# Splitting the turn of expert 1's rows into two halves and moving the destination sums from expert 0 to expert 1

A Trainium2 kernel in raw Bass, reviewed for correctness before it was run.

## The reference

~~~python
import math
import jax, jax.numpy as jnp
from jax import lax
import numpy as np
D_MODEL = 1024
BATCH = 1
SEQ = 512
DEPTH = 2
DEC_BATCH = 8
DEC_SEQ = 1
PAST_LEN = 4096
PAGE_SIZE = 128
N_MIXERS = 2
N_A_LAYERS = (DEPTH + 1) // 2
N_B_LAYERS = DEPTH // 2
D_CONV = D_MODEL
CONV_A_W = 3
D_RNN = D_MODEL
N_RG_BLOCKS = 8
RG_BLOCK = D_RNN // N_RG_BLOCKS
CONV_B_W = 4
RG_C = 8.0
N_GROUPS = 4
EXP_PER_GROUP = 8
N_EXPERTS = N_GROUPS * EXP_PER_GROUP
TOP_K = 2
D_EXPERT = 512
MOE_BLOCK = 128
ALPHA = (2.0 * DEPTH) ** 0.25
BETA = (8.0 * DEPTH) ** -0.25
LN_EPS = 1e-5
kernel_name = "hybrid_shortconv_rglru_hmoe_step"
def layer_norm(x, g, b):
    xf = x.astype(jnp.float32)
    mu = jnp.mean(xf, axis=-1, keepdims=True)
    var = jnp.mean(jnp.square(xf - mu), axis=-1, keepdims=True)
    y = (xf - mu) * lax.rsqrt(var + LN_EPS)
    return (y * g.astype(jnp.float32) + b.astype(jnp.float32)).astype(x.dtype)
def causal_dwconv(u, buf, w):
    width = w.shape[0]
    s = u.shape[1]
    full = jnp.concatenate([buf.astype(u.dtype), u], axis=1)
    out = full[:, 0:s] * w[0]
    for k in range(1, width):
        out = out + full[:, k:k + s] * w[k]
    return out, full[:, s:]
def short_conv_mixer(x, buf, w_in, conv_w, w_out):
    bcx = jnp.einsum('bsd,de->bse', x, w_in)
    gb, gc, xh = jnp.split(bcx, 3, axis=-1)
    conv, new_buf = causal_dwconv(gc * xh, buf, conv_w)
    y = jnp.einsum('bsc,cd->bsd', gb * conv, w_out)
    return y, new_buf
def block_diag(x, w, bias):
    b, s, _ = x.shape
    xb = x.reshape(b, s, N_RG_BLOCKS, RG_BLOCK)
    y = jnp.einsum('bsnk,nkj->bsnj', xb, w).reshape(b, s, D_RNN)
    return y + bias
def rglru(x, h0, ga_w, ga_b, gx_w, gx_b, lam):
    r = jax.nn.sigmoid(block_diag(x, ga_w, ga_b).astype(jnp.float32))
    i = jax.nn.sigmoid(block_diag(x, gx_w, gx_b).astype(jnp.float32))
    log_a = -RG_C * r * jax.nn.softplus(-lam.astype(jnp.float32))
    a = jnp.exp(log_a)
    mult = jnp.sqrt(-jnp.expm1(2.0 * log_a))
    bterm = mult * (i * x.astype(jnp.float32))
    bterm = bterm.at[:, 0].add(a[:, 0] * h0.astype(jnp.float32))
    def combine(left, right):
        a1, b1 = left
        a2, b2 = right
        return a1 * a2, a2 * b1 + b2
    _, h = lax.associative_scan(combine, (a, bterm), axis=1)
    return h.astype(x.dtype), h[:, -1].astype(h0.dtype)
def rglru_mixer(x, conv_buf, h0, w_in, conv_w, conv_b, ga_w, ga_b, gx_w, gx_b, lam, w_out):
    gx = jnp.einsum('bsd,de->bse', x, w_in)
    gate, xr = jnp.split(gx, 2, axis=-1)
    xc, new_buf = causal_dwconv(xr, conv_buf, conv_w)
    xc = xc + conv_b
    h, h_last = rglru(xc, h0, ga_w, ga_b, gx_w, gx_b, lam)
    y = jnp.einsum('bsc,cd->bsd', jax.nn.gelu(gate, approximate=True) * h, w_out)
    return y, new_buf, h_last
def hier_moe(x, w_group, w_expert, w_gate, w_up, w_down):
    bsz, s, d = x.shape
    t = bsz * s
    x2 = x.reshape(t, d)
    gp = jax.nn.softmax((x2 @ w_group).astype(jnp.float32), axis=-1)
    g = jnp.argmax(gp, axis=-1).astype(jnp.int32)
    gw = jnp.max(gp, axis=-1)
    el = (x2 @ w_expert).astype(jnp.float32).reshape(t, N_GROUPS, EXP_PER_GROUP)
    el = jnp.take_along_axis(el, g[:, None, None], axis=1)[:, 0]
    ep = jax.nn.softmax(el, axis=-1)
    vals, idx = lax.top_k(ep, TOP_K)
    vals = vals / jnp.sum(vals, axis=-1, keepdims=True)
    wts = gw[:, None] * vals
    eid = (g[:, None] * EXP_PER_GROUP + idx).reshape(-1).astype(jnp.int32)
    tok = jnp.repeat(jnp.arange(t, dtype=jnp.int32), TOP_K)
    wa = wts.reshape(-1)
    n_assign = t * TOP_K
    order = jnp.argsort(eid)
    eid_s, tok_s, w_s = eid[order], tok[order], wa[order]
    counts = jnp.zeros((N_EXPERTS,), jnp.int32).at[eid].add(1)
    starts = jnp.cumsum(counts) - counts
    pcounts = (counts + MOE_BLOCK - 1) // MOE_BLOCK * MOE_BLOCK
    pend = jnp.cumsum(pcounts)
    pstarts = pend - pcounts
    dest = pstarts[eid_s] + (jnp.arange(n_assign, dtype=jnp.int32) - starts[eid_s])
    n_blk = (n_assign + N_EXPERTS * (MOE_BLOCK - 1) + MOE_BLOCK - 1) // MOE_BLOCK
    p_rows = n_blk * MOE_BLOCK
    row_tok = jnp.full((p_rows,), t, jnp.int32).at[dest].set(tok_s)
    x_pad = jnp.concatenate([x2, jnp.zeros((1, d), x2.dtype)], axis=0)
    xs = x_pad[row_tok].reshape(n_blk, MOE_BLOCK, d)
    blk_e = jnp.clip(jnp.searchsorted(pend, jnp.arange(n_blk, dtype=jnp.int32) * MOE_BLOCK, side='right'),
                     0, N_EXPERTS - 1).astype(jnp.int32)
    def expert_block(args):
        xb, e = args
        hmid = jax.nn.silu(xb @ w_gate[e]) * (xb @ w_up[e])
        return hmid @ w_down[e]
    out = lax.map(expert_block, (xs, blk_e)).reshape(p_rows, d)
    y_rows = out[dest] * w_s[:, None].astype(out.dtype)
    y = jax.ops.segment_sum(y_rows, tok_s, num_segments=t)
    return y.reshape(bsz, s, d)
def setup_inputs(seed: int = 0) -> dict:
    key = jax.random.key(seed)
    ks = iter(jax.random.split(key, 40))
    f32 = jnp.float32
    def nrm(shape, scale):
        return jax.random.normal(next(ks), shape, f32) * scale
    x_prompt = nrm((BATCH, SEQ, D_MODEL), 1.0)
    x_sample = nrm((DEC_BATCH, DEC_SEQ, D_MODEL), 1.0)
    state_conv_a = nrm((N_A_LAYERS, DEC_BATCH, CONV_A_W - 1, D_CONV), 1.0)
    state_conv_b = nrm((N_B_LAYERS, DEC_BATCH, CONV_B_W - 1, D_RNN), 1.0)
    state_h = nrm((N_B_LAYERS, DEC_BATCH, D_RNN), 0.5)
    a_w_in = nrm((N_A_LAYERS, D_MODEL, 3 * D_CONV), D_MODEL ** -0.5)
    a_conv_w = nrm((N_A_LAYERS, CONV_A_W, D_CONV), CONV_A_W ** -0.5)
    a_w_out = nrm((N_A_LAYERS, D_CONV, D_MODEL), D_CONV ** -0.5 * BETA)
    b_w_in = nrm((N_B_LAYERS, D_MODEL, 2 * D_RNN), D_MODEL ** -0.5)
    b_conv_w = nrm((N_B_LAYERS, CONV_B_W, D_RNN), CONV_B_W ** -0.5)
    b_conv_b = nrm((N_B_LAYERS, D_RNN), 0.01)
    b_gate_a_w = nrm((N_B_LAYERS, N_RG_BLOCKS, RG_BLOCK, RG_BLOCK), RG_BLOCK ** -0.5)
    b_gate_a_b = nrm((N_B_LAYERS, D_RNN), 0.01)
    b_gate_x_w = nrm((N_B_LAYERS, N_RG_BLOCKS, RG_BLOCK, RG_BLOCK), RG_BLOCK ** -0.5)
    b_gate_x_b = nrm((N_B_LAYERS, D_RNN), 0.01)
    a_c = jax.random.uniform(next(ks), (N_B_LAYERS, D_RNN), f32, 0.9, 0.999)
    a_base = a_c ** (1.0 / RG_C)
    b_lambda = jnp.log(a_base) - jnp.log1p(-a_base)
    b_w_out = nrm((N_B_LAYERS, D_RNN, D_MODEL), D_RNN ** -0.5 * BETA)
    ln1_g = 1.0 + nrm((DEPTH, D_MODEL), 0.02)
    ln1_b = nrm((DEPTH, D_MODEL), 0.02)
    ln2_g = 1.0 + nrm((DEPTH, D_MODEL), 0.02)
    ln2_b = nrm((DEPTH, D_MODEL), 0.02)
    moe_w_group = nrm((DEPTH, D_MODEL, N_GROUPS), D_MODEL ** -0.5)
    moe_w_expert = nrm((DEPTH, D_MODEL, N_EXPERTS), D_MODEL ** -0.5)
    moe_w_gate = nrm((DEPTH, N_EXPERTS, D_MODEL, D_EXPERT), D_MODEL ** -0.5)
    moe_w_up = nrm((DEPTH, N_EXPERTS, D_MODEL, D_EXPERT), D_MODEL ** -0.5)
    moe_w_down = nrm((DEPTH, N_EXPERTS, D_EXPERT, D_MODEL), D_EXPERT ** -0.5 * BETA)
    return {
        "x_prompt": x_prompt, "x_sample": x_sample,
        "state_conv_a": state_conv_a, "state_conv_b": state_conv_b, "state_h": state_h,
        "a_w_in": a_w_in, "a_conv_w": a_conv_w, "a_w_out": a_w_out,
        "b_w_in": b_w_in, "b_conv_w": b_conv_w, "b_conv_b": b_conv_b,
        "b_gate_a_w": b_gate_a_w, "b_gate_a_b": b_gate_a_b,
        "b_gate_x_w": b_gate_x_w, "b_gate_x_b": b_gate_x_b,
        "b_lambda": b_lambda, "b_w_out": b_w_out,
        "ln1_g": ln1_g, "ln1_b": ln1_b, "ln2_g": ln2_g, "ln2_b": ln2_b,
        "moe_w_group": moe_w_group, "moe_w_expert": moe_w_expert,
        "moe_w_gate": moe_w_gate, "moe_w_up": moe_w_up, "moe_w_down": moe_w_down,
    }
def reference(x_prompt, x_sample, state_conv_a, state_conv_b, state_h,
              a_w_in, a_conv_w, a_w_out,
              b_w_in, b_conv_w, b_conv_b, b_gate_a_w, b_gate_a_b, b_gate_x_w, b_gate_x_b,
              b_lambda, b_w_out,
              ln1_g, ln1_b, ln2_g, ln2_b,
              moe_w_group, moe_w_expert, moe_w_gate, moe_w_up, moe_w_down):
    xp, xs = x_prompt, x_sample
    bp = x_prompt.shape[0]
    conv_a_p, conv_a_s, conv_b_p, conv_b_s, h_p, h_s = [], [], [], [], [], []
    for i in range(DEPTH):
        j = i // N_MIXERS
        if i % N_MIXERS == 0:
            buf0 = jnp.zeros((bp, CONV_A_W - 1, D_CONV), xp.dtype)
            yp, nbp = short_conv_mixer(xp, buf0, a_w_in[j], a_conv_w[j], a_w_out[j])
            ys, nbs = short_conv_mixer(xs, state_conv_a[j], a_w_in[j], a_conv_w[j], a_w_out[j])
            conv_a_p.append(nbp)
            conv_a_s.append(nbs)
        else:
            buf0 = jnp.zeros((bp, CONV_B_W - 1, D_RNN), xp.dtype)
            h0 = jnp.zeros((bp, D_RNN), state_h.dtype)
            yp, nbp, hlp = rglru_mixer(xp, buf0, h0, b_w_in[j], b_conv_w[j], b_conv_b[j],
                                      b_gate_a_w[j], b_gate_a_b[j], b_gate_x_w[j], b_gate_x_b[j],
                                      b_lambda[j], b_w_out[j])
            ys, nbs, hls = rglru_mixer(xs, state_conv_b[j], state_h[j], b_w_in[j], b_conv_w[j], b_conv_b[j],
                                      b_gate_a_w[j], b_gate_a_b[j], b_gate_x_w[j], b_gate_x_b[j],
                                      b_lambda[j], b_w_out[j])
            conv_b_p.append(nbp)
            conv_b_s.append(nbs)
            h_p.append(hlp)
            h_s.append(hls)
        xp = layer_norm(ALPHA * xp + yp, ln1_g[i], ln1_b[i])
        xs = layer_norm(ALPHA * xs + ys, ln1_g[i], ln1_b[i])
        mp = hier_moe(xp, moe_w_group[i], moe_w_expert[i], moe_w_gate[i], moe_w_up[i], moe_w_down[i])
        ms = hier_moe(xs, moe_w_group[i], moe_w_expert[i], moe_w_gate[i], moe_w_up[i], moe_w_down[i])
        xp = layer_norm(ALPHA * xp + mp, ln2_g[i], ln2_b[i])
        xs = layer_norm(ALPHA * xs + ms, ln2_g[i], ln2_b[i])
    new_conv_a_prompt = jnp.stack(conv_a_p, axis=0)
    new_conv_a_sample = jnp.stack(conv_a_s, axis=0)
    new_conv_b_prompt = jnp.stack(conv_b_p, axis=0)
    new_conv_b_sample = jnp.stack(conv_b_s, axis=0)
    new_h_prompt = jnp.stack(h_p, axis=0)
    new_h_sample = jnp.stack(h_s, axis=0)
    return (xp, xs, new_conv_a_prompt, new_conv_a_sample, new_conv_b_prompt, new_conv_b_sample,
            new_h_prompt, new_h_sample)
_drawn_inputs = setup_inputs
def setup_inputs(seed=0):
    import zlib
    import numpy as np
    out = dict(_drawn_inputs(seed))
    spreads = {}
    factors = {'b_gate_a_b': 25.662, 'b_gate_x_b': 8.0}
    for name, (base, spread) in spreads.items():
        noise = np.random.default_rng([zlib.crc32(name.encode()), seed]).standard_normal(out[name].shape)
        drawn = base * np.exp(spread * noise) if base else spread * noise
        out[name] = __import__('jax').numpy.asarray(drawn.astype(out[name].dtype))
    for name, factor in factors.items():
        out[name] = (out[name] * factor).astype(out[name].dtype)
    return out
~~~

## The kernel before

This version passed the check below.

Parts that the change does not touch are left out, as marked.

~~~python
from contextlib import ExitStack
import concourse.bass as bass
from concourse import mybir
F32 = mybir.dt.float32
BF16 = mybir.dt.bfloat16
I32 = mybir.dt.int32
ALU = mybir.AluOpType
ACT = mybir.ActivationFunctionType
AX = mybir.AxisListType.X
P = 128
D = 1024
KT = D // P
SEQ = 512
DEC = 8
T = SEQ + DEC
TT = 104
NT = T // TT
LAST = SEQ - (NT - 1) * TT
HALF = T // 2
DEPTH = 2
ALPHA = (2.0 * DEPTH) ** 0.25
LN_EPS = 1e-5
RG_C = 8.0
GELU_C = 0.7978845608028654
GELU_A = 0.044715
GROUPS = 4
EPG = 8
NE = GROUPS * EPG
TOPK = 2
FE = 512
FT = FE // P
FH = FE // 2
ROWS = 64
CAP = ROWS
Q = ROWS // 2
OVER = T * TOPK // CAP
NBLK = NE + OVER
MAXQ = -(-T // CAP) - 1
RING = 10
SLOT = KT * FE
BIG = 1.0e30
NOROW = 4096
CONSTS = 20
NODEST = 8192
WA, WB = 3, 4
R_SA = 0
R_WA = R_SA + DEC * (WA - 1)
R_SB = R_WA + WA
R_H = R_SB + DEC * (WB - 1)
R_WB = R_H + DEC
R_BB = R_WB + WB
R_GA = R_BB + 1
R_GX = R_GA + 1
R_LAM = R_GX + 1
# ... lines 55 to 58 left out
NROW = R_B2 + DEPTH
U_IN = (KT, KT // 2 + 1)
U_OUT = 2
POS_IN = (0, U_IN[0] + U_OUT + 3 * NE)
POS_OUT = (POS_IN[0] + U_IN[0], POS_IN[1] + U_IN[1])
POS_EXP = (POS_OUT[0] + U_OUT, POS_OUT[1] + U_OUT)
OUT_BUFS = 3
IN_BUFS = 2
SUMS, TURN_END, SPREAD = 3, 4, 22
SUM_BANK = (5, 0)
ON_TENSOR = ((0, 1, 1, 1, 1), (0, 1, 2, 2, 2))
TURN_BANKS = ((4, 7), (2, 3))
FIRST_WARM = 2
ROW_IN = 1
WARM = 12
GATE_BANK = 6
NC = GROUPS + NE
END = NE - 1
LAST_NORM = SPREAD + NT + 2
CHOSEN = tuple(range(TURN_END + 1, SPREAD + 2, 2))
SPLIT = [p + u for p in POS_EXP for u in range(3)]
UNITS = [(c, j) for c in range(0, KT, 2) for j in (1, 2, 0)][1:]
TURNING = (4, 5, 3)
FIXED = (None, 6, 7, 0, 1, 2)
FREED_BY = (None, 1, 2, 4, 5, 6)
KH = KT // 2
PLAIN = 2
SMALL_LOADS = 4
# ... lines 87 to 89 left out
DENSE = U_IN[0] + U_OUT
CYCLE = ((2, 3, 4, 5, 6, 7, 0, 1, 8, 9), (0, 1, 8, 9, 2, 5, 6, 3, 4, 7))
SCRATCH = ((0, 1), (5, 6, 7))
ROOM = ((6, 6, 6, 6, 6, 6, 8, 8, 9, 10), (1, 2, 3, 4, 5, 6, 7, 8, 9, 9))
# ... lines 94 to 98 left out
EARLY = [(q, i) for i in (1, 5) for q in range(KT // 2)]
LATE = [(q, i) for q in range(KT // 2) for i in (6, 7, 4)] + [(q, i) for q in range(KT // 2) for i in (3, 2)]
NPART = len(EARLY) + len(LATE)
OUT_BANKS = ([(5, 3, 0, 1, 2, 4)[g % 6] for g in range(NPART)],
             [g % 4 if g < 8 else (4, 5, 0, 1, 2, 3)[(g - 8) % 6] for g in range(NPART)])
STATE_BANK = 0
COMPLETE = (1, 3, 5, 7, 0, 2, 4, 6)
# ... lines 106 to 134 left out
def build(nc, a, outs):
    y_prompt, y_sample, na_p, na_s, nb_p, nb_s, nh_p, nh_s = outs
    with ExitStack() as ctx:
        def sb(name, shape, dt=F32):
            return ctx.enter_context(nc.sbuf_tensor(name, shape, dt))
        def sem(name):
            return ctx.enter_context(nc.semaphore(name))
        def sems(name, n):
            return [sem(f"{name}{i}") for i in range(n)]
        x1_dram = [nc.dram_tensor(f"x1_{l}", [T, D], F32).ap() for l in range(DEPTH)]
        rows_dram = nc.dram_tensor("yrows", [T + P - TT, TOPK, D], F32).ap()
        half_rows = rows_dram.rearrange("t k (h n) -> (t k h) n", h=2)
        ring = sb("ring", [P, RING, SLOT])
        A = sb("A", [P, KT * T])
        Bt = sb("Bt", [P, KT * T])
        C = sb("C", [P, NT * D + TT])
# ... lines 151 to 176 left out
        ps = ctx.enter_context(nc.psum_tensor("ps", [P, 8, 512], F32))
# ... lines 178 to 292 left out
        L = range(DEPTH)
# ... lines 294 to 337 left out
        scaled = sem("scaled")
        logit_mm = sem("logit_mm")
        gaps_ok = sem("gaps_ok")
        exp_ok = sem("exp_ok")
        pick_ok = sem("pick_ok")
        rank_mm = sem("rank_mm")
        expert0_dve = sem("expert0_dve")
        expert0_mm = sem("expert0_mm")
        rows0_ok = sem("rows0_ok")
        hot_ok = sem("hot_ok")
        idx_mm = sem("idx_mm")
        idx_ok = [sem(f"idx_ok{l}") for l in L]
        over_done = [sem(f"over_done{l}") for l in L]
        gath = [sem(f"gath{l}_{j}") for l in L for j in range(IN_BUFS)]
        t_mm = [sem(f"t_mm{l}") for l in L]
        t_sb = [sem(f"t_sb{l}") for l in L]
        gu_mm = [sem(f"gu_mm{l}") for l in L]
        silu_ok = [sem(f"silu_ok{l}") for l in L]
        hid_ok = [sem(f"hid_ok{l}") for l in L]
        y_mm = [sem(f"y_mm{l}") for l in L]
        y_act = [sem(f"y_act{l}") for l in L]
        h_mm = [sem(f"h_mm{l}") for l in L]
        h_sb = [sem(f"h_sb{l}") for l in L]
        y_out = sems("y_out", OUT_BUFS)
        v_cur = [sem(f"v_cur{l}") for l in L]
# ... lines 363 to 402 left out
        def _(sp):
# ... lines 404 to 406 left out
            def expert(l, pos, e):
                for u, w in enumerate((gates, ups, downs)):
                    s = ring_slot(pos + u)
                    if pos + u - RING in SPLIT:
                        half = KT * FE // 2
                        if pos + u - RING in POS_EXP:
                            sp.wait_ge(freed, freed_after(pos + u - RING) - 2)
                            sp.dma_start(ring[:, s, :half // 2], w[l][e][:, :half // 2]).then_inc(loaded[s], 16)
                            sp.wait_ge(freed, freed_after(pos + u - RING) - 1)
                            sp.dma_start(ring[:, s, half // 2:half], w[l][e][:, half // 2:half]).then_inc(loaded[s], 16)
                        else:
                            sp.wait_ge(freed, freed_after(pos + u - RING) - 1)
# ... lines 419 to 429 left out
                    if e == END and u > 0:
                        half = KT * FE // 2
                        first, second = ((w[l][e][:, :half], w[l][e][:, half:]) if u == 1
                                         else (w[l][e][:, 0, :], w[l][e][:, 1, :]))
                        sp.dma_start(ring[:, s, :half], first).then_inc((last_up, last_down)[u - 1], 16)
                        sp.dma_start(ring[:, s, half:], second).then_inc(loaded[s], 16)
                        continue
                    whole = w[l][e] if u < 2 else w[l][e].rearrange("p h n -> p (h n)")
# ... lines 438 to 457 left out
            for l in L:
# ... lines 459 to 473 left out
                for u in range(U_OUT):
# ... lines 475 to 477 left out
                    if l == 0 and u == 1:
                        sp.wait_ge(zero_ok, 1)
                        for i in range(NT + 1):
                            n_ = TT if i < NT else P - TT
                            sp.dma_start(rows_dram[i * TT:i * TT + n_].rearrange("t k (h n) -> t (k h) n", h=2),
                                         zeros[:n_].unsqueeze(1).broadcast_to([n_, 2 * TOPK, 512])).then_inc(zero_out, 16)
                        sp.wait_ge(zero_out, 16 * (NT + 1))
                    sp.dma_start(out, w_out[l][:, :, u * FE:(u + 1) * FE]).then_inc(loaded[ring_slot(pos)], 16)
# ... lines 486 to 492 left out
                with sp.If(n_over > 0):
                    sp.wait_ge(y_mm[l], END)
                    with sp.Fori(0, n_over) as o:
                        sp.wait_ge(v_y[l], o + 1)
# ... lines 497 to 507 left out
        def _(pool):
# ... lines 509 to 527 left out
            pool.iota(iota[:, :], pattern=[[1, NBLK]], base=0, channel_multiplier=0,
                      allow_small_or_imprecise_dtypes=True).then_inc(consts, 1)
            places = slotno[:, :].rearrange("t (a b c u) -> t u a b c", a=2, b=8, c=2)
            for u, (step_, base) in enumerate(((1, 0), (-1, CAP // 2 - 1))):
                pool.iota(places[:, u], pattern=[[step_, 2], [2 * step_, 8], [CAP // 2, 2]], base=base,
                          channel_multiplier=0, allow_small_or_imprecise_dtypes=True).then_inc(consts, 1)
            pool.memset(picked[:, NT, :], 0.0).then_inc(consts, 1)
            pool.memset(idx[:, :], NOROW).then_inc(consts, 1)
            pool.iota(thr[:, :], pattern=[[CAP, MAXQ]], base=CAP, channel_multiplier=0,
                      allow_small_or_imprecise_dtypes=True).then_inc(consts, 1)
            pool.iota(tokid[:, :], pattern=[[TT, NT]], base=-NOROW, channel_multiplier=1,
                      allow_small_or_imprecise_dtypes=True).then_inc(consts, 1)
            pool.iota(destid[:, :, :], pattern=[[2, TOPK], [4 * TT, NT]], base=-NODEST, channel_multiplier=4,
                      allow_small_or_imprecise_dtypes=True).then_inc(consts, 1)
            pool.iota(rev[:, :], pattern=[[-1, NE]], base=NE, channel_multiplier=0,
                      allow_small_or_imprecise_dtypes=True).then_inc(consts, 1)
            pool.wait_ge(consts, CONSTS)
            for l in L:
# ... lines 546 to 552 left out
                def gather(e):
                    if e >= IN_BUFS:
                        pool.wait_ge(t_mm[l], e - IN_BUFS + 2)
                    pool.indirect_dma_start(
                        out=xg[e % IN_BUFS], out_offset=None, in_=x1_dram[l],
                        in_offset=bass.IndirectOffsetOnAxis(ap=idx[:, e:e + 1], axis=0),
                        bounds_check=T - 1, oob_is_err=False,
                    ).then_inc(gath[IN_BUFS * l + e % IN_BUFS], 16)
                def scatter(rows, where, done):
                    pool.indirect_dma_start(
# ... lines 563 to 607 left out
        def _(pe):
# ... lines 609 to 673 left out
            def out_factors(l, q, i):
# ... lines 675 to 679 left out
                return w, (lambda k: x[i][:, k, :]) if i in x else (lambda k: out_piece(l, t[i], k))
            def out_product(l, q, i, g, lo=0, hi=KH, free=0):
                w, x = out_factors(l, q, i)
                for k in range(lo, hi):
                    mm = pe.matmul(ps[:, out_bank(l, g), :HALF], w[:, k, :], x(k), start=(k == 0), stop=(k == KH - 1))
                    if free and k == lo:
                        mm.then_inc(freed, free)
                return mm
            for l in L:
                if l == 1:
                    def rg_gates(c):
# ... lines 691 to 696 left out
                        for g in range(2):
                            for hf in range(2):
# ... lines 699 to 702 left out
                                if c == KT - 1 and g == 0 and hf == 0:
                                    mm.then_inc(freed, 1)
                            mm.then_inc(mm_gate, 1)
                    pe.wait_ge(xT_dve, NT)
                    pe.wait_ge(xT_act, NT)
# ... lines 708 to 717 left out
                def state_rows():
# ... lines 719 to 721 left out
                    mm.then_inc(st_mm, 1)
                def logits(n, free=0):
                    m = COMPLETE[n]
                    pe.wait_ge(zT_done, KT * l + n + 1)
                    if n == 0:
                        pe.wait_ge(wg_ok, l + 1)
                    for hf in range(2):
                        mm = pe.matmul(logit_rows(hf), wr[:, m, :], xT[:, m, hf * HALF:(hf + 1) * HALF],
                                       start=(n == 0), stop=False)
                        if free and hf == 0:
                            mm.then_inc(freed, free)
                def turn_token(i):
                    if i >= 3:
# ... lines 735 to 769 left out
                def late_sum(q, i):
                    if i == 6:
                        pe.wait_ge(sum_ok, 2 * KT * l + (KH + q + 1 if l == 0 else 3 * q + 2))
                    if i == 7:
                        pe.wait_ge(sum_ok, 2 * KT * l + (KT + q + 1 if l == 0 else 3 * q + 3))
                    if i == 3:
                        pe.wait_ge(sum_ok, 2 * KT * l + KT + KH + q + 1)
                pe.wait_ge(h_done[l], KH)
                for n in range(4):
                    early_part(n)
# ... lines 780 to 788 left out
                for n in range(3):
                    pe.wait_ge(piece_ok, 5 * l + 3 + n)
                    out_product(l, *LATE[n], late_at(n), KH - 1, KH).then_inc(out_mm, 1)
                pe.wait_ge(h_done[l], KT)
                for n in range(3, len(LATE)):
# ... lines 794 to 800 left out
                    if (q, i) == (2, 3) or (l, q, i) == (1, 0, 3):
                        free = 1
                    out_product(l, q, i, late_at(n), free=free).then_inc(out_mm, 1)
                    if q and i == 7:
                        logits(q - 1)
# ... lines 806 to 820 left out
                pe.matmul(ps[:TT, 6, 200:200 + 2 * NC], wr[:, 0, NC:NC + 1].broadcast_to([P, TT]),
                          csum[:, :, :].rearrange("p a c -> p (a c)"), start=True, stop=True).then_inc(logit_mm, 1)
                for i in range(1, NT - 1):
                    turn_token(i)
                pe.wait_ge(expert0_dve, (2 + len(CHOSEN)) * l + 1)
                pe.matmul(ps[:TT, 7, 256:256 + NT], before[:, :], picked0[:, :], start=True, stop=False)
                for j in range(NT - 1):
# ... lines 828 to 830 left out
                turn_token(NT - 1)
                pe.wait_ge(expert0_dve, (2 + len(CHOSEN)) * l + 2)
                for i in range(NT):
                    pe.wait_ge(xn_done, 2 * NT * l + i + 1)
# ... lines 835 to 847 left out
                for q in range(2):
                    pe.wait_ge(rows0_ok, (2 + len(CHOSEN)) * l + q + 1)
                    rv = rows0[:, q * 256:(q + 1) * 256].rearrange("r (p b) -> r b p", b=2)
                    for b in range(2):
                        mm = pe.transpose(ps[:, q, b * P:(b + 1) * P], rv[:, b, :], ident[:, :])
                    mm.then_inc(t_mm[l], 1)
                def row_numbers():
                    for c in range(TOPK * NT):
# ... lines 856 to 861 left out
                def sums(at, n_, hot, width, rhs):
# ... lines 863 to 867 left out
                    return mm
                def destinations():
                    pe.wait_ge(hot_ok, 4 * l + 3)
                    sums(64, NE, rowhot, ROWS, lambda c: ohdest[:, c // NT, c % NT, :]).then_inc(idx_mm, 1)
                def overflow_rows():
                    pe.wait_ge(hot_ok, 4 * l + 4)
                    sums(128, OVER, rowover, Q, lambda c: blkhot[:, c, :])
                    sums(192, OVER, rowover, ROWS, lambda c: blkdest[:, c, :]).then_inc(idx_mm, 1)
                def turn_rows(x, done, free=False, ks=range(KT)):
                    xv = x.rearrange("r (p k) -> r k p", k=KT)
                    for k in ks:
                        mm = pe.transpose(ps[:, k // 4, (k % 4) * P:(k % 4 + 1) * P], xv[:, k, :], ident[:, :])
                        if free and k == 0:
                            mm.then_inc(freed, 1)
                    if KT - 1 in ks:
                        mm.then_inc(done, 1)
                def choose_rows(e):
                    pe.wait_ge(expert0_dve, chosen_before(l, e) + 2 * (l + 1) + 1)
                    for i in range(NT):
                        xv = xk[i].rearrange("r (p q h b) -> r h q p b", q=2, h=2, b=2)
                        for h in range(2):
                            mm = pe.matmul(ps[h * ROWS:(h + 1) * ROWS, 7, :], slots1[:, i, :], xv[:, h],
                                           start=(i == 0), stop=(i == NT - 1))
                            if i == 0 and h == 0:
                                mm.then_inc(freed, 1)
                    mm.then_inc(expert0_mm, 1)
                def turn_chosen(e):
                    pe.wait_ge(rows0_ok, chosen_before(l, e) + 2 * (l + 1) + 1)
                    for q in range(2):
                        rv = rows1[:, q * 256:(q + 1) * 256].rearrange("r (p b) -> r b p", b=2)
                        for b in range(2):
                            mm = pe.transpose(ps[:, q, b * P:(b + 1) * P], rv[:, b, :], ident[:, :])
                    mm.then_inc(t_mm[l], 1)
                def half_in(first_half, u, k, n):
                    if k == 0:
                        pe.wait_ge(first_half, 16 * (l + 1))
                    if k == n // 2:
                        pos = POS_EXP[l] + 3 * END + u
                        pe.wait_ge(loaded[ring_slot(pos)], load_target(pos))
                def project(u, slot, free, first=False, split=False, halves=False):
                    for k in range(KT):
                        if halves:
                            half_in(last_up, 1, k, KT)
                        if first and k == KT // 2:
                            row_numbers()
                        if first and k in (0, 2):
                            pe.wait_ge(t_sb[l], k // 2 + 1)
                        if first and k == KT // 2:
                            pe.wait_ge(t_dve, l + 1)
                        for hf in range(2):
                            col = k * FE + hf * FH
                            mm = pe.matmul(ps[hf * ROWS:(hf + 1) * ROWS, (GATE_BANK, 3)[u], :FH],
                                           xgT[:, k, :], ring[:, slot, col:col + FH],
                                           start=(k == 0), stop=(k == KT - 1))
                            if free and (k, hf) in (((1, 1), (KT // 2 - 1, 1)) if first else ((0, 0),)):
                                mm.then_inc(freed, 1)
                            if split and (k, hf) == (KT // 2 - 1, 1):
                                mm.then_inc(freed, 1)
                    return mm
                spare = [ring_slot(POS_EXP[l] + 3 * (END - 1) + u) for u in range(3)]
                def spread_norm(q, g, b):
                    for n_, (r, h, bank) in enumerate(((g, 0, 5), (g, 1, 7), (b, 0, 5), (b, 1, 7))):
# ... lines 930 to 935 left out
                        mm.then_inc(bc_mm, 1)
                def turn_hidden(done, free=False):
                    gv = gated.rearrange("r (p k) -> r k p", k=2)
                    for c in range(2):
# ... lines 940 to 942 left out
                    mm.then_inc(done, 1)
                def down(slot, done, split=False, halves=False):
                    for m in range(FT):
                        if halves:
# ... lines 947 to 949 left out
                            mm = pe.matmul(ps[nh * ROWS:(nh + 1) * ROWS, 2, :], hidT[:, at:at + ROWS],
                                           ring[:, slot, m * D + nh * 512:m * D + (nh + 1) * 512],
                                           start=(m == 0), stop=(m == FT - 1))
                        if split and m == FT // 2 - 1:
                            mm.then_inc(freed, 1)
                    mm.then_inc(done, 1)
                def expert(e, sums_too=False):
                    pos = POS_EXP[l] + 3 * e
                    slots = [ring_slot(pos + u) for u in range(3)]
                    if e > 0:
                        pe.wait_ge(t_sb[l], e + 2)
                    pe.wait_ge(loaded[slots[0]], load_target(pos))
                    project(0, slots[0], True, first=(e == 0)).then_inc(mm_gate, 1)
                    if e < END:
                        pe.wait_ge(loaded[slots[1]], load_target(pos + 1))
                    b = (e + 1) % IN_BUFS
                    project(1, slots[1], True, split=(e == 0), halves=(e == END)).then_inc(gu_mm[l], 1)
                    def next_rows(free, ks=range(KT)):
                        pe.wait_ge(gath[IN_BUFS * l + b], gathered(e + 1))
                        turn_rows(xg[b], t_mm[l], free, ks)
                    if e + 1 in CHOSEN:
                        choose_rows(e + 1)
                    elif 0 < e < END:
                        next_rows(True, range(KT // 2))
                    if sums_too:
                        overflow_rows()
                    if e == 0:
                        pe.wait_ge(idx_ok[l], 1)
                        state_rows()
                    pe.wait_ge(hid_ok[l], e + 1)
                    turn_hidden(h_mm[l], e in (0, END))
                    if e + 1 in CHOSEN:
                        turn_chosen(e + 1)
                    elif 0 < e < END:
                        next_rows(False, range(KT // 2, KT))
                    if e < END:
                        pe.wait_ge(loaded[slots[2]], load_target(pos + 2))
                    pe.wait_ge(h_sb[l], e + 1)
                    pe.wait_ge(y_act[l], e)
                    down(slots[2], y_mm[l], split=(e == 0), halves=(e == END))
                    if e == 0:
                        pe.wait_ge(st_sb, 2 * (l + 1))
                        next_rows(False)
                        destinations()
                def turn_end():
                    pe.wait_ge(end_ok, l + 1)
                    for i in range(NT):
                        for h in range(2):
                            mm = pe.matmul(ps[h * ROWS:(h + 1) * ROWS, 7 - 2 * (i // 4), (i % 4) * TT:(i % 4 + 1) * TT],
                                           hotend[:, i, :], ident[:TT, :TT], start=True, stop=True)
                    mm.then_inc(end_mm, 1)
                for e in range(END):
                    expert(e, sums_too=(e == SUMS))
                    if e == TURN_END:
                        turn_end()
                    if e == SPREAD:
# ... lines 1006 to 1012 left out
                with pe.If(n_over > 0):
                    pe.wait_ge(y_act[l], END)
                    pe.wait_ge(t_sb[l], NE + 1)
                    pe.matmul(ps[:ROWS, 3, :ROWS], ident[:, :ROWS], ident[:, :ROWS], start=True,
                              stop=True).then_inc(v_y[l], 1)
                    with pe.Fori(0, n_over) as o:
                        pe.wait_ge(v_gath[l], o * 16 + 16)
# ... lines 1020 to 1023 left out
                        project(0, spare[0], False)
                        project(1, spare[1], False).then_inc(v_gu[l], 1)
                        pe.wait_ge(v_hid[l], o + 1)
                        turn_hidden(v_hmm[l])
# ... lines 1028 to 1077 left out
        def _(act):
# ... lines 1079 to 1087 left out
            act.activation(spx[:, 2, :], spx[:, 1, :], ACT.Exp, scale=-1.0).then_inc(lam_ok, 1)
            def halves(v):
                return v.rearrange("p (a b) -> p a b", a=2)
            def banks(pair):
                return ps[:, 2 * pair:2 * pair + 2, :HALF]
            for c in range(2):
                act.wait_ge(mm_in[0], c + 1)
                act.activation(halves(tmp[c]), banks(c), ACT.Copy).then_inc(ev_a[0], 1)
            for u in range(len(UNITS)):
                act.wait_ge(mm_in[0], PLAIN + 7 * u + 1)
# ... lines 1098 to 1107 left out
            for l in L:
# ... lines 1109 to 1114 left out
                if l == 1:
# ... lines 1116 to 1118 left out
                    def recurrence_gates(c):
                        act.wait_ge(mm_gate, NE + 2 * c + 1)
                        if c >= 1:
                            act.wait_ge(h_done[1], c)
                        act.activation(halves(tmp[2]), banks(2), ACT.Tanh, bias=feat[:, c, R_GA:R_GA + 1],
                                       scale=0.5).then_inc(sig_ok, 1)
                        act.wait_ge(mm_gate, NE + 2 * c + 2)
                        act.activation(halves(tmp[3]), banks(3), ACT.Tanh, bias=feat[:, c, R_GX:R_GX + 1],
                                       scale=0.5).then_inc(sig_ok, 1)
                        act.wait_ge(sig_ok, 2 * c + 2)
                        half = spx[:, 0, c:c + 1]
                        act.activation(tmp[4], tmp[2], ACT.Exp, scale=half, bias=half).then_inc(act_gate, 1)
                        act.activation(tmp[5], tmp[2], ACT.Tanh, scale=half, bias=half).then_inc(act_gate, 1)
                        if c < KT - 1:
                            gelu(c)
# ... lines 1134 to 1136 left out
                    for c in range(KT):
# ... lines 1138 to 1142 left out
                        if c >= 2:
                            act.wait_ge(h_done[1], c - 1)
                        act.activation(halves(tmp[c % 2]), banks(1), ACT.Copy).then_inc(ev_b[1], 1)
                        if c >= 1:
                            recurrence_gates(c - 1)
# ... lines 1148 to 1183 left out
                store(NT - 1)
                act.wait_ge(expert0_mm, (2 + len(CHOSEN)) * l + 2)
                for q in range(2):
                    act.activation(rows0[:, q * 256:(q + 1) * 256], ps[:, 6, q * 256:(q + 1) * 256], ACT.Copy
                                   ).then_inc(rows0_ok, 1)
                act.wait_ge(t_mm[l], 1)
                for h in range(2):
                    for b in range(2):
                        k, at = 2 * h + b, b * P + h * ROWS
                        ins = act.activation(xgT[:, k, :], ps[:, 0, at:at + ROWS], ACT.Identity,
                                             bias=gb[:, 2 * l + 1, k:k + 1], scale=gb[:, 2 * l, k:k + 1])
                    ins.then_inc(t_sb[l], 1)
                act.wait_ge(gaps_ok, 2 * l + 2)
                act.activation(gex, gsh, ACT.Exp).then_inc(exp_ok, 1)
# ... lines 1198 to 1281 left out
        def _(dve):
# ... lines 1283 to 1441 left out
            for l in L:
# ... lines 1443 to 1611 left out
                step(stt(elm.rearrange("p i (g e) -> p i g e", g=GROUPS),
                         ohg.unsqueeze(3).broadcast_to([TT, NT, GROUPS, EPG]), -BIG,
                         el.rearrange("p i (g e) -> p i g e", g=GROUPS), ALU.mult, ALU.add))
                dve.wait_ge(expert0_mm, (2 + len(CHOSEN)) * l + 1)
                step(stt(v5(13), ps[:TT, 7, 256:256 + NT], 1.0, picked0[:, :], ALU.add, ALU.mult))
                stt(slots0, slotno[:, :].unsqueeze(1).broadcast_to([TT, NT, ROWS]), 1.0, over(v5(13), ROWS),
# ... lines 1618 to 1633 left out
                step(tt(prod, oh.rearrange("p k i e -> p k (i e)"), ranked, ALU.mult))
                dve.wait_ge(t_mm[l], 2)
                for h in range(2):
                    for b in range(2):
# ... lines 1638 to 1675 left out
                def overflow():
# ... lines 1677 to 1683 left out
                    step(tt(rowover, over10(v10(4), ROWS), slotno[:, :].unsqueeze(1).broadcast_to([TT, TOPK * NT, ROWS]),
                            ALU.is_equal))
                    step(tt(blkhot, over10(v10(7), OVER),
                            iota[:, NE:NBLK].unsqueeze(1).broadcast_to([TT, TOPK * NT, OVER]), ALU.is_equal))
                    for k in range(TOPK):
                        b = slice(k * NT, (k + 1) * NT)
                        tt(blkdest[:, b, :], blkhot[:, b, :], over(destid[:, k, :], OVER), ALU.mult)
                        ins = tt(blkhot[:, b, :], blkhot[:, b, :], over(tokid[:, :], OVER), ALU.mult)
                    ins.then_inc(hot_ok, 1)
                    step(tt(ovcmp, cum[0:1, :].unsqueeze(1).broadcast_to([1, OVER, NE]),
                            iota[0:1, :OVER].unsqueeze(2).broadcast_to([1, OVER, NE]), ALU.is_le))
                    step(dve.tensor_reduce(s10[0:1, 8:12, :].rearrange("p a b -> p (a b)")[:, :OVER], ovcmp, AX, ALU.add))
                    dve.wait_ge(idx_mm, 3 * l + 2)
                    tsc(dest[:, :NE], ps[:, 5, 64:64 + NE], dest_base[:, 0:1], ALU.add).then_inc(idx_ok[l], 1)
                def overflow_blocks():
                    dve.wait_ge(idx_mm, 3 * l + 3)
                    for h in range(2):
                        b = slice(h * ROWS, h * ROWS + Q)
                        tsc(idx[b, NE:], ps[b, 5, 128:128 + OVER], float(NOROW), ALU.add)
                    tsc(dest[:, NE:], ps[:, 5, 192:192 + OVER], dest_base[:, 0:1], ALU.add)
                    dve.tensor_copy(over_i[:, OVER:], cum[0:1, NE - 1:])
                    tsc(over_i[:, :OVER], s10[0:1, 8:12, :].rearrange("p a b -> p (a b)")[:, :OVER], float(NE - 1),
                        ALU.min).then_inc(idx_ok[l], 1)
                def turned_rows(done, half, ready, v, n_half):
                    dve.wait_ge(done, v)
                    turned = ps[:, 0:2, :].rearrange("p b (k h u q) -> p (b k) h u q", h=2, u=2, q=Q)
                    tt(xgT.rearrange("p k (h q) -> p k h q", h=2), turned[:, :, :, 0, :],
                       gb[:, 2 * l, :].unsqueeze(2).unsqueeze(3).broadcast_to([P, KT, 2, Q]), ALU.mult).then_inc(half, 1)
                    dve.wait_ge(half, n_half)
                    tt(xgT, xgT, gb[:, 2 * l + 1, :].unsqueeze(2).broadcast_to([P, KT, ROWS]), ALU.add).then_inc(ready, 1)
                def turned_chosen(done, half, ready, v, n_half):
                    dve.wait_ge(done, v)
                    out = xgT.rearrange("p (q h b) t -> p q b h t", q=2, h=2)
                    g = gb[:, 2 * l, :].rearrange("p (q h b) -> p q b h", q=2, h=2)
                    for q in range(2):
                        ins = tt(out[:, q], ps[:, q, :2 * P].rearrange("p (b h t) -> p b h t", b=2, h=2),
                                 g[:, q].unsqueeze(3).broadcast_to([P, 2, 2, ROWS]), ALU.mult)
                    ins.then_inc(half, 1)
                    dve.wait_ge(half, n_half)
                    tt(xgT, xgT, gb[:, 2 * l + 1, :].unsqueeze(2).broadcast_to([P, KT, ROWS]), ALU.add).then_inc(ready, 1)
                def places():
                    step(stt(place, over(s10[:, 1, :NT], NE), 1.0, oh[:, 0], ALU.add, ALU.mult))
                    step(stt(key, over(s10[:, 1, NT:], NE), 1.0, oh[:, 1], ALU.add, ALU.mult))
                    step(tt(place, place, key, ALU.add))
                def slots(e):
                    if e > CHOSEN[0]:
                        dve.wait_ge(expert0_mm, chosen_before(l, e) + 2 * (l + 1))
                    stt(slots1, slotno[:, :].unsqueeze(1).broadcast_to([TT, NT, ROWS]), 1.0, over(place[:, :, e], ROWS),
                        ALU.add, ALU.is_equal).then_inc(expert0_dve, 1)
                def hidden(ready):
                    tt(gated, gated, ps[:, 3, :FH], ALU.mult).then_inc(ready, 1)
                def turned_hidden(ready):
                    dve.tensor_copy(hidT, ps[:, 4, :FT * ROWS]).then_inc(ready, 1)
                def expert(e, more=True):
                    dve.wait_ge(silu_ok[l], e + 1)
                    dve.wait_ge(gu_mm[l], e + 1)
                    hidden(hid_ok[l])
                    dve.wait_ge(h_mm[l], e + 1)
                    dve.wait_ge(y_mm[l], e)
                    turned_hidden(h_sb[l])
                    if more:
                        (turned_chosen if e + 1 in CHOSEN else turned_rows)(t_mm[l], g_mul, t_sb[l], e + 3, END * l + e + 1)
                def residual(i):
                    step(tt(xk[i], xk[i], gain, ALU.mult))
                    return tt(xk[i], xk[i], shift, ALU.add)
                def end_rows():
                    step(tt(rowhot, rowhot, over10(v10(11), ROWS), ALU.mult))
                    step(tsc(v10(5), v10(6), -1.0, ALU.mult, 1.0, ALU.add))
                    step(tt(v10(4), v10(11), v10(5), ALU.mult))
                    step(tt(wts[:, :], wts[:, :], v10(4), ALU.subtract))
                    tt(hotend, rowhot[:, :NT, :], rowhot[:, NT:, :], ALU.add).then_inc(end_ok, 1)
                def weight_idents():
                    tt(scaled_ident, ident[:TT, :TT].unsqueeze(1).broadcast_to([TT, 9, TT]),
                       wts[:, :9].unsqueeze(2).broadcast_to([TT, 9, TT]), ALU.mult)
                    tt(last_ident, ident[:TT, :TT], wts[:, 9:10].broadcast_to([TT, TT]), ALU.mult).then_inc(diag_ok, 1)
                def end_turned():
                    dve.wait_ge(end_mm, l + 1)
                    dve.tensor_copy(endT[:, :4 * TT], ps[:, 7, :4 * TT])
                    dve.tensor_copy(endT[:, 4 * TT:], ps[:, 5, :TT]).then_inc(endT_ok, 1)
                for e in range(END):
                    expert(e)
                    if e == CHOSEN[0] - 2:
                        places()
                    if e + 2 in CHOSEN:
                        slots(e + 2)
                    if e == 0:
                        overflow()
                        end_rows()
                    if e == SUMS:
                        overflow_blocks()
                    if e == TURN_END:
                        end_turned()
                        weight_idents()
                    if e == SPREAD + 1:
                        dve.wait_ge(bc_ok, 4 * (l + 1))
                        dve.wait_ge(x1_out, 16 * 2 * (l + 1))
                        dve.wait_ge(row_in, 16 * (ROW_IN + 3 * (l + 1)))
                    if SPREAD < e <= SPREAD + NT:
                        ins = residual(e - SPREAD - 1)
                    if e == SPREAD + NT:
                        ins.then_inc(scaled, 1)
                n_over = dve.value_load(over_i[0:1, OVER:OVER + 1], min_val=0, max_val=OVER)
                with dve.If(n_over > 0):
                    dve.wait_ge(y_mm[l], END)
                    with dve.Fori(0, n_over) as o:
                        turned_rows(v_tmm[l], v_mul[l], v_tsb[l], o + 1, o + 1)
# ... lines 1790 to 1849 left out
_OUTS = [(1, SEQ, D), (DEC, 1, D), (1, 1, WA - 1, D), (1, DEC, WA - 1, D), (1, 1, WB - 1, D),
# ... lines 1851 to 1863 left out
def kernel(**inputs):
# ... lines 1865 to 1869 left out
    for name, x in laid_out(np, inputs).items():
        arrays[f"in_{name}"] = x
        args[name] = nc.dram_tensor(f"in_{name}", x.shape, mybir.dt.from_np(x.dtype), kind="ExternalInput").ap()
    outs = [nc.dram_tensor(f"out_{i}", list(s), F32, kind="ExternalOutput").ap() for i, s in enumerate(_OUTS)]
# ... lines 1874 to 1877 left out
~~~

## The change

The change shortens the gap between expert 0 and expert 1 in each layer. Expert 1's gathered rows are transposed in two halves, one PSUM bank each, so the vector engine can scale and shift the first half while the tensor engine turns the second. Expert 1's gate projection then starts on the first half and waits for the rest only at its middle k. The scatter-destination sums, which nothing needs that early, move out of the gap into expert 1, and `end_rows` moves with them.

~~~diff
--- before.py
+++ after.py
@@ -346,8 +346,10 @@
         rows0_ok = sem("rows0_ok")
         hot_ok = sem("hot_ok")
         idx_mm = sem("idx_mm")
         idx_ok = [sem(f"idx_ok{l}") for l in L]
+        early_rows = sem("early_rows")
+        late_rows = sem("late_rows")
         over_done = [sem(f"over_done{l}") for l in L]
         gath = [sem(f"gath{l}_{j}") for l in L for j in range(IN_BUFS)]
         t_mm = [sem(f"t_mm{l}") for l in L]
         t_sb = [sem(f"t_sb{l}") for l in L]
@@ -880,8 +882,9 @@
                         if free and k == 0:
                             mm.then_inc(freed, 1)
                     if KT - 1 in ks:
                         mm.then_inc(done, 1)
+                    return mm
                 def choose_rows(e):
                     pe.wait_ge(expert0_dve, chosen_before(l, e) + 2 * (l + 1) + 1)
                     for i in range(NT):
                         xv = xk[i].rearrange("r (p q h b) -> r h q p b", q=2, h=2, b=2)
@@ -903,16 +906,18 @@
                         pe.wait_ge(first_half, 16 * (l + 1))
                     if k == n // 2:
                         pos = POS_EXP[l] + 3 * END + u
                         pe.wait_ge(loaded[ring_slot(pos)], load_target(pos))
-                def project(u, slot, free, first=False, split=False, halves=False):
+                def project(u, slot, free, first=False, split=False, halves=False, second=False):
                     for k in range(KT):
                         if halves:
                             half_in(last_up, 1, k, KT)
                         if first and k == KT // 2:
                             row_numbers()
                         if first and k in (0, 2):
                             pe.wait_ge(t_sb[l], k // 2 + 1)
+                        if second and k == KT // 2:
+                            pe.wait_ge(late_rows, l + 1)
                         if first and k == KT // 2:
                             pe.wait_ge(t_dve, l + 1)
                         for hf in range(2):
                             col = k * FE + hf * FH
@@ -958,9 +963,9 @@
                     slots = [ring_slot(pos + u) for u in range(3)]
                     if e > 0:
                         pe.wait_ge(t_sb[l], e + 2)
                     pe.wait_ge(loaded[slots[0]], load_target(pos))
-                    project(0, slots[0], True, first=(e == 0)).then_inc(mm_gate, 1)
+                    project(0, slots[0], True, first=(e == 0), second=(e == 1)).then_inc(mm_gate, 1)
                     if e < END:
                         pe.wait_ge(loaded[slots[1]], load_target(pos + 1))
                     b = (e + 1) % IN_BUFS
                     project(1, slots[1], True, split=(e == 0), halves=(e == END)).then_inc(gu_mm[l], 1)
@@ -972,8 +977,10 @@
                     elif 0 < e < END:
                         next_rows(True, range(KT // 2))
                     if sums_too:
                         overflow_rows()
+                    if e == 1:
+                        destinations()
                     if e == 0:
                         pe.wait_ge(idx_ok[l], 1)
                         state_rows()
                     pe.wait_ge(hid_ok[l], e + 1)
@@ -988,10 +995,11 @@
                     pe.wait_ge(y_act[l], e)
                     down(slots[2], y_mm[l], split=(e == 0), halves=(e == END))
                     if e == 0:
                         pe.wait_ge(st_sb, 2 * (l + 1))
-                        next_rows(False)
-                        destinations()
+                        pe.wait_ge(gath[IN_BUFS * l + b], gathered(e + 1))
+                        turn_rows(xg[b], t_mm[l], False, range(KH)).then_inc(early_rows, 1)
+                        turn_rows(xg[b], t_mm[l], False, range(KH, KT))
                 def turn_end():
                     pe.wait_ge(end_ok, l + 1)
                     for i in range(NT):
                         for h in range(2):
@@ -1692,8 +1700,9 @@
                     ins.then_inc(hot_ok, 1)
                     step(tt(ovcmp, cum[0:1, :].unsqueeze(1).broadcast_to([1, OVER, NE]),
                             iota[0:1, :OVER].unsqueeze(2).broadcast_to([1, OVER, NE]), ALU.is_le))
                     step(dve.tensor_reduce(s10[0:1, 8:12, :].rearrange("p a b -> p (a b)")[:, :OVER], ovcmp, AX, ALU.add))
+                def destinations():
                     dve.wait_ge(idx_mm, 3 * l + 2)
                     tsc(dest[:, :NE], ps[:, 5, 64:64 + NE], dest_base[:, 0:1], ALU.add).then_inc(idx_ok[l], 1)
                 def overflow_blocks():
                     dve.wait_ge(idx_mm, 3 * l + 3)
@@ -1710,8 +1719,17 @@
                     tt(xgT.rearrange("p k (h q) -> p k h q", h=2), turned[:, :, :, 0, :],
                        gb[:, 2 * l, :].unsqueeze(2).unsqueeze(3).broadcast_to([P, KT, 2, Q]), ALU.mult).then_inc(half, 1)
                     dve.wait_ge(half, n_half)
                     tt(xgT, xgT, gb[:, 2 * l + 1, :].unsqueeze(2).broadcast_to([P, KT, ROWS]), ALU.add).then_inc(ready, 1)
+                def turned_halves():
+                    for half, turned_half in enumerate((early_rows, t_mm[l])):
+                        dve.wait_ge(turned_half, (l + 1, 3)[half])
+                        ks = slice(half * KH, (half + 1) * KH)
+                        turned = ps[:, half, :].rearrange("p (k h u q) -> p k h u q", h=2, u=2, q=Q)
+                        step(tt(xgT[:, ks].rearrange("p k (h q) -> p k h q", h=2), turned[:, :, :, 0, :],
+                                gb[:, 2 * l, ks].unsqueeze(2).unsqueeze(3).broadcast_to([P, KH, 2, Q]), ALU.mult))
+                        tt(xgT[:, ks], xgT[:, ks], gb[:, 2 * l + 1, ks].unsqueeze(2).broadcast_to([P, KH, ROWS]), ALU.add
+                           ).then_inc((t_sb[l], late_rows)[half], 1)
                 def turned_chosen(done, half, ready, v, n_half):
                     dve.wait_ge(done, v)
                     out = xgT.rearrange("p (q h b) t -> p q b h t", q=2, h=2)
                     g = gb[:, 2 * l, :].rearrange("p (q h b) -> p q b h", q=2, h=2)
@@ -1740,10 +1758,12 @@
                     hidden(hid_ok[l])
                     dve.wait_ge(h_mm[l], e + 1)
                     dve.wait_ge(y_mm[l], e)
                     turned_hidden(h_sb[l])
-                    if more:
-                        (turned_chosen if e + 1 in CHOSEN else turned_rows)(t_mm[l], g_mul, t_sb[l], e + 3, END * l + e + 1)
+                    if e == 0:
+                        turned_halves()
+                    elif more:
+                        (turned_chosen if e + 1 in CHOSEN else turned_rows)(t_mm[l], g_mul, t_sb[l], e + 3, (END - 1) * l + e)
                 def residual(i):
                     step(tt(xk[i], xk[i], gain, ALU.mult))
                     return tt(xk[i], xk[i], shift, ALU.add)
                 def end_rows():
@@ -1767,8 +1787,10 @@
                     if e + 2 in CHOSEN:
                         slots(e + 2)
                     if e == 0:
                         overflow()
+                    if e == 1:
+                        destinations()
                         end_rows()
                     if e == SUMS:
                         overflow_blocks()
                     if e == TURN_END:
~~~

## The check

The check is the build for the chip, then a run in the instruction-level simulator with its race detector on. The run must end, and the outputs must be finite and agree with the reference within bounds. The ways it can end:

A. it passes
B. a data race: two accesses to the same memory (SBUF, PSUM or DRAM) that nothing orders, a PSUM bank conflict among them
C. a semaphore race: a wait that different increments can meet, or an increment or clear that is not ordered with a wait and can change what the wait sees
D. deadlock or hang: instructions wait on each other for ever, whether the build finds the cycle, the simulator stops, or the run times out
E. NaN or inf turns up in an output or on the way
F. wrong values: finite, but they differ from the reference by more than the check allows
G. a read of memory that was never written or still holds another tile's data, or an access out of bounds
H. the build refuses the kernel: no space, an operand or instruction that the hardware rules do not allow, or a check of the builder such as low-precision accumulation
I. the chip stops the program with an error

## The review, before the run

**PSUM banks 0 and 1.** `turn_rows` writes `ps[:, k // 4, ...]`, so `range(KH)` fills bank 0 and `range(KH, KT)` fills bank 1. DVE reads `ps[:, half, :]`. It reads bank 0 after `early_rows`, while PE writes only bank 1, and it reads bank 1 after `t_mm[l] >= 3`. PE's next write to these banks is expert 1's `next_rows(True, ...)`. That comes after the `late_rows` wait inside `project(0)`, so both DVE reads are finished. The state rows in banks 0 and 1 are still guarded by the kept `st_sb` wait.

**xgT.** DVE overwrites it only after `gu_mm[l] >= 1`, when expert 0's projections are done. PE reads k 0..3 after `t_sb[l] >= 3` and k 4..7 after `late_rows >= l + 1`. The second-half writes overlap PE reads of disjoint columns only. The multiply and the in-place add are separated by `step`.

**Counts.**
- `t_mm`: two for expert 0, and the second half makes 3. The first call adds none because `KT - 1` is not in `range(4)`. Later waits of `e + 3` are unchanged.
- `t_sb`: two from ACT, then one from the first half, giving 3. The total stays 2 + 31 = NE + 1.
- `g_mul`: expert 0 no longer increments it, so there are 30 per layer. `(END - 1) * l + e` gives 1..30, then 31..60, which matches.
- `early_rows` and `late_rows`: one increment per layer, waited at l + 1.
- `freed`: both versions pass `free=False` at this place, so SP's targets do not move.
- `idx_mm`: the order is still row numbers, destinations (3l+2), overflow (3l+3).

**Moved destinations.** PE at e = 1 waits for `hot_ok >= 4l+3`. DVE supplies this no later than `overflow()`, which precedes DVE's `expert(1)` and no longer waits for `idx_mm`. DVE's `destinations()` follows its `expert(1)`, whose `t_mm >= 4` wait is met by PE later in e = 1. No PE/DVE cycle exists. `end_rows` rewrites `rowhot` only after the `idx_mm` wait, hence after PE has read it. `end_ok` is needed first at TURN_END = 4.

**Bank 5.** PE writes columns 64..95 at e = 1 and DVE reads them after its `expert(1)`. PE's next visible use of the bank is `overflow_rows` at e = 3. PE passes `hid_ok >= 3` in e = 2 first, and DVE issues that after the read. No accumulation group is open in bank 5, so `start=True` damages nothing.

**Scratch lifetimes.** `rowhot` and `ohdest` must now survive into expert 1. Before PE's sums finish, DVE and ACT can newly write only `gated`. No shown line puts the two in the same memory.

**Shapes.** 512 = 4·2·2·32 fits `"p (k h u q)"`. `xgT[:, ks]` becomes [P, 4, 2, 32] and `gb[:, 2 * l, ks]` broadcasts to the same shape. The arithmetic per element is unchanged. There is one PSUM input per DVE instruction.

**Least trusted place.** This is Pool's issue order, which is not shown. `idx_ok[l]` reaches 2 only after DVE's `expert(1)`, which needs expert 2's rows. If Pool waits for 2 to scatter expert 0 before it issues `gather(2)`, then PE (stuck in `next_rows`), Pool and DVE wait on each other. `gather(2)` waits only for `t_mm >= 2`, which is met before expert 0's output exists. With two input buffers its natural place is ahead of that scatter. `gather(3)` after the scatter is harmless, because PE needs it only in e = 2, and DVE's `destinations()` depends on nothing in PE's e = 2. ACT first reuses an output buffer at e = 3, so its three buffers also tolerate the later scatter.

Two more semaphores are allocated. The trn2 core has 256, of which some are reserved, and the visible declarations give no sign of running out.

Chances: A 0.76, B 0.06, C 0.02, D 0.10, E 0.01, F 0.02, G 0.01, H 0.02, I 0.00.

Forecast: A

## The result

The version passed the check. It also gave the right result on a Trainium2 chip.

## Which parts matter

Each of these was run through the same check:

- the change without its part at lines 915 to 962 (from `if first and k == KT // 2:`) of the kernel before: failed with a data race ("RaceCondition: Single-core race (core 0) / READ(A) without proper synchronization with prior op WRITE(A) which is DVE instruction #383, but this READ is only synchronized with DVE instructions through #382. / Prior Instruction I-8929 : DVE TensorTensor wait:S[t_mm0]>=3 out=[dt.float32@A_set+3328:[[4160, 128], [1, 256]]] in=[dt.float32@ps_set+512:[[4096, 128], [64, 8], [1, 32]], dt.float32@gb_set+4:[[32, 128], [1, 4], [0, 2], [0, 32]]] op=AluOpType.mult  update:S[dve_c]++1")
- the change without its part at lines 976 to 993 (from `if e == 0:`) of the kernel before: deadlocked ("DeadlockException: Deadlock detected! / simulate(): machine quiescent with 17 timeline(s) still parked — deadlock: /   core 0 I-111: parked on SemWait { wait: SyncWait { sync_type: semaphore, id: 125, ant_name: Some("freed"), wait_mode: sem_ge_imm, wait_value: Some(17), wait_reg: None }, receive_overhead_ns: 0 }")

## Why

The half-split turn holds because each half has its own completion count, and each reader of `xgT` waits for the half it is about to read.

**Reading `xgT`.** Expert 1's gate projection starts after `pe.wait_ge(t_sb[l], e + 2)`, which is 3. Two of those increments come from ACT's copies for expert 0. The third comes from the first half of `turned_halves`. Columns k 4..7 are covered only by `pe.wait_ge(late_rows, l + 1)` at `k == KT // 2`.

The first run with a part left out decides this place. That part is the added wait together with `second=(e == 1)` in the call. Without it the run failed with a data race on A. The unordered write can be decoded:
- It waits for `t_mm0` at 3 and reads `ps_set+512`, which is bank 1.
- It reads the gains from `gb_set+4`, which are ks 4..7 of layer 0.
- It writes 256 columns, which is KH · ROWS = 4 · 64.

So it is the second half's multiply. The message says the read is ordered with DVE only through #382, and the write is #383. That fits a reader holding only the first half's signal. The message does not name the reading engine; the projection is the reader the code points to.

**Signalling the first half.** The second run leaves out PE's two calls of `turn_rows`, the `early_rows` increment, and the move of `destinations()` to `e == 1`. In code order, DVE's `expert(0)` reaches `turned_halves` and waits for `early_rows` at 1. The shown code has no other increment of it, so DVE stays there. PE, after expert 0's `down`, turns all the rows and enters `destinations()`, which waits for `hot_ok`. If it passes that, expert 1 waits for `t_sb` at 3, an increment that lies behind DVE's wait. PE therefore stops and `freed` stops rising. The printed waiter, `freed` at 17, is downstream of this. The shown lines do not settle which of PE's two waits held it.

**Counts.** `turn_rows` increments `done` only `if KT - 1 in ks`. The first call adds nothing to `t_mm`, and the second brings it to 3. An increment on both calls would have let the second half start too early (not run). `g_mul` loses expert 0's increment, so its targets become `(END - 1) * l + e`, giving 1..30 and then 31..60. Keeping `END * l + e + 1` would ask for one count too many from the start (not run).

**PSUM.** PE fills bank 1 while DVE reads bank 0. The Trainium skill's page "PSUM — Partial Sum Buffer" places the hazard in one bank and quadrant, so different banks may overlap. The next turn into both banks comes after PE has passed `late_rows`.

**`rowhot`.** `end_rows` rewrites it in place, and PE's destination sums read it. Both sides moved to `e == 1`, and DVE waits for `idx_mm` at 3l + 2 first. Leaving `end_rows` under `e == 0` would have lost that order (not run).

**Not settled by the evidence.** The passing run shows that Pool's order of gathers and scatters does not block, but the order itself is not shown. No run separates the move of `destinations()` from the split on PE's side. No timing is shown.

## On a chip

The version gave the right result on a Trainium2 chip, so the value check is not left open, but one run covers only the interleavings that occurred. The overlap of PE writing bank 1 with DVE reading bank 0 rests on the bank rule of the Trainium skill's page "PSUM — Partial Sum Buffer", which says the hardware raises an error on a collision and does not arbitrate.

## The review in hindsight

The forecast was right. The deciding step was to pair each half with its own signal: "PE reads k 0..3 after `t_sb[l] >= 3` and k 4..7 after `late_rows >= l + 1`." The first run with a part left out confirms that the second of these carries the order, and its race is exactly the write the review assigned to `late_rows`.

The counts for `t_mm`, `t_sb` and `g_mul` were worked with numbers and agree with the code. The review also listed `early_rows` as one increment per layer against a wait at l + 1. The second run, which left out that increment together with PE's split and PE's move of `destinations()`, ended in a deadlock.

The place named as least trusted, Pool's issue order, could not be closed from the visible lines, and a chance of 0.10 for a deadlock was reasonable. The argument that `gather(2)` naturally precedes the scatter was plausible, and the pass is consistent with it.

## What to carry to other kernels

When one producing step is split into two halves, give every reader a wait for the half it reads, and check which half each old signal now covers (here `t_sb` at 3 covers only the first half, and `t_mm` at 3 comes with the second). The run without the second wait raced on exactly the second half. Recount every semaphore whose increments the split removes, adds or moves, and check that a new wait has its increment on the other engine: in the second run, which lacked that increment among other parts, the machine stopped, and the tool printed a waiter far from the cause.
